# A change to a kernel

A Trainium2 kernel in raw Bass. Each change is traced through the code before it is run; then its result is given, and at the end why.

## The inputs

From the reference program:

~~~python
D_MODEL = 2048
BATCH = 1
SEQ = 512
DEPTH = 2
DEC_BATCH = 8
DEC_SEQ = 4
PAST_LEN = 1024
PAGE_SIZE = 128
N_A_LAYERS = DEPTH // 2
N_B_LAYERS = DEPTH - N_A_LAYERS
D_RNN = (D_MODEL * 5) // 4
LRU_BLOCK = 256
N_LRU_BLOCKS = D_RNN // LRU_BLOCK
CONV_W = 4
LRU_C = 8.0
HEAD_DIM = 128
N_HEADS = D_MODEL // HEAD_DIM
KV_HEADS = 4
GROUP = N_HEADS // KV_HEADS
ATT_WIDTH = N_HEADS * HEAD_DIM
KV_WIDTH = KV_HEADS * HEAD_DIM
Q_BLOCK = 128
LOGIT_BIAS_INIT = -8.0
EPS = 1e-6
kernel_name = "yoco_rglru_stickbreaking_step"
~~~

The reference program's inputs, by name, type and shape:

~~~text
x_prompt: float32 [1, 512, 2048]
x_sample: float32 [8, 4, 2048]
cache_k: float32 [80, 128, 4, 128]
cache_v: float32 [80, 128, 4, 128]
state_conv: float32 [8, 1, 3, 2560]
state_h: float32 [8, 1, 2560]
page_table: int32 [8, 8]
g_pre: float32 [2, 2048]
g_post: float32 [2, 2048]
a_w_in: float32 [1, 2048, 5120]
a_conv_w: float32 [1, 4, 2560]
a_conv_b: float32 [1, 2560]
a_w_r: float32 [1, 10, 256, 256]
a_b_r: float32 [1, 2560]
a_w_i: float32 [1, 10, 256, 256]
a_b_i: float32 [1, 2560]
a_lambda: float32 [1, 2560]
a_w_out: float32 [1, 2560, 2048]
kv_norm: float32 [2048]
w_k: float32 [2048, 512]
w_v: float32 [2048, 512]
b_w_in: float32 [1, 2048, 4096]
b_logit: float32 [1, 16]
b_w_out: float32 [1, 2048, 2048]
~~~

## The kernel

This version passes the check below. Parts that the changes do not touch are left out, as marked.

~~~python
from contextlib import ExitStack
import concourse.bass as bass
from concourse import mybir
F32 = mybir.dt.float32
F32R = mybir.dt.float32r
BF16 = mybir.dt.bfloat16
I32 = mybir.dt.int32
ALU = mybir.AluOpType
ACT = mybir.ActivationFunctionType
P = 128
D = 2048
KD = D // P
# ... lines 13 to 16 left out
HALF = TOK // 2
RNN = 2560
KR = RNN // P
# ... lines 20 to 25 left out
NH, NKV, GRP = 16, 4, 4
# ... lines 27 to 36 left out
G_PRE0, G_PRE1, G_POST0, G_POST1, G_KV = range(5)
# ... lines 38 to 44 left out
B_FULL, B_SPLIT = KD - 6, 6
# ... lines 46 to 51 left out
E_FULL, E_SPLIT = KD - 6, 6
EH0 = E0 + 2 * E_FULL
H_UNITS = 4 * E_SPLIT
UNITS = EH0 + H_UNITS
# ... lines 56 to 58 left out
SQ3 = B_FULL + 2 * B_SPLIT
SE0 = SD0 + 2 * NKV + 2 * NH
SH0 = SE0 + E_FULL
RESIDUAL_AT = [2 * E_SPLIT + 2 + o * 9 // KD for o in range(KD)]
# ... lines 63 to 80 left out
        self.eng, self.sem, self.origin, self.local = eng, sem, 0, 0
    def done(self, ins):
        ins.then_inc(self.sem, 1)
        self.local += 1
        self.eng.wait_ge(self.sem, self.origin + self.local)
# ... lines 86 to 91 left out
def build(nc, a, out):
    ctx = ExitStack()
    with ctx:
        def sem(name):
            return ctx.enter_context(nc.semaphore(name))
# ... lines 97 to 107 left out
        Y, Y_AT = sb("Y", [P, KR, TOK])
        raw, _ = sb("raw", [P, 2, UT, P])
        WS, _ = sb("WS", [P, 2, 2, UT, P], F32R)
        GW, GW_AT = sb("GW", [P, 2, 2, BLK])
        GWS, GWS_AT = sb("GWS", [P, 2, 2, 2, BLK], F32R)
        T, T_AT = sb("T", [P, 12, 572])
        RS, _ = sb("RS", [P, TOK])
        CH, CH_AT = sb("CH", [P, KR, CROWS])
        C8, _ = sb("C8", [P, 2, KR])
        SM, _ = sb("SM", [P, 8, KR])
        GN, _ = sb("GN", [P, KD, 5])
        SO, SO_AT = sb("SO", [P, KR, SCOLS])
        IDN, _ = sb("IDN", [P, P])
        ONE, _ = sb("ONE", [P, P])
        TRI, _ = sb("TRI", [P, 2, P], F32R)
        HIDE, _ = sb("HIDE", [P, 2 * P], BF16)
        IDR, _ = sb("IDR", [P, P], BF16)
        BIAS, _ = sb("BIAS", [P, NH])
        QS, _ = sb("QS", [P, NH * NS + GRP * NT])
        KST, _ = sb("KST", [P, NKV, NS])
        VST, _ = sb("VST", [P, KVW])
        PT, _ = sb("PT", [1, NB * NPAGE], I32)
        KVP = [sb("KVP0", [P, 4, SEQ], F32R, offset=GWS_AT)[0], sb("KVP1", [P, 4, SEQ], F32R, offset=Y_AT + KD * TOK * 4)[0]]
        KPG = [sb("KPG0", [P, 4, KVW], offset=GWS_AT)[0], sb("KPG1", [P, 4, KVW], offset=U_AT + 2 * KD * TOK * 4)[0]]
        VPG, _ = sb("VPG", [P, 4, KVW], offset=U_AT + 2 * KD * TOK * 4 + 4 * KVW * 4)
        KPT, _ = sb("KPT", [P, 4, KVW], offset=Y_AT + KD * TOK * 4)
        WPT, _ = sb("WPT", [P, 2, SEQ], offset=GW_AT)
        RUN, _ = sb("RUN", [P, SEQ], offset=CH_AT)
        NEW, _ = sb("NEW", [P, KR * SCOLS], offset=SO_AT)
        YO, _ = sb("YO", [P, 3, D], offset=U_AT)
# ... lines 138 to 141 left out
        WSX, _ = sb("WSX", [P, 2, 2, UT, P], F32R, offset=U_AT + 32 * TOK * 4)
        NRM, _ = sb("NRM", [P, 3, TOK], offset=U_AT + 32 * TOK * 4)
        SSQ, _ = sb("SSQ", [P, 4, 5])
        RT, _ = sb("RT", [P, 5, 5])
# ... lines 146 to 149 left out
        PS = ctx.enter_context(nc.psum_tensor("PS", [P, 2, 2, 512], F32))
# ... lines 151 to 156 left out
        x_back = [sem(f"x_back{n}") for n in range(4)]
# ... lines 158 to 177 left out
        q_high = sem("q_high")
        q_low = sem("q_low")
        sgb_ready = sem("sgb_ready")
        silu_done = sem("silu_done")
        qk_done = sem("qk_done")
        z_abs = sem("z_abs")
        z_out = sem("z_out")
        l_ready = sem("l_ready")
        sp_ready = sem("sp_ready")
        logs_ready = sem("logs_ready")
        sp_high = sem("sp_high")
        sp_low = sem("sp_low")
        later_done = sem("later_done")
        arg_ready = sem("arg_ready")
        rest_done = sem("rest_done")
        at_exp = sem("at_exp")
        at_high = sem("at_high")
        at_low = sem("at_low")
        pv_done = sem("pv_done")
        o_out = sem("o_out")
# ... lines 198 to 203 stand in the diff
        half_in = [sem("half_in0"), sem("half_in1")]
        keys_in = [sem("keys_in0"), sem("keys_in1")]
        values_in = sem("values_in")
        last_values_in = sem("last_values_in")
        kp_t = sem("kp_t")
        kp_even = sem("kp_even")
        kp_odd = sem("kp_odd")
        kp_used = sem("kp_used")
        d_mask = sem("d_mask")
        d_cleared = sem("d_cleared")
        d_rows = sem("d_rows")
        d_rows_t = sem("d_rows_t")
        d_consts = sem("d_consts")
        d_z = sem("d_z")
        d_zout = sem("d_zout")
        d_l = sem("d_l")
        d_scan = sem("d_scan")
        d_arg = sem("d_arg")
        d_exp = sem("d_exp")
        d_at = sem("d_at")
# ... lines 224 to 241 left out
        unit_done = sem("unit_done")
        strip_out = sem("strip_out")
# ... lines 244 to 252 left out
        x_sq = sem("x_sq")
# ... lines 254 to 302 left out
        HALF_COLS = (0, P, HALF - P)
        def half(h):
            return slice(h * HALF, (h + 1) * HALF)
        def split_strip(v):
            hs = v // 2
            return hs, E_FULL + hs % E_SPLIT, hs // E_SPLIT
        def b_strip(v):
            hs = v // 3
            return hs, B_FULL + hs % B_SPLIT, hs // B_SPLIT
# ... lines 312 to 335 left out
        def _(sp):
# ... lines 337 to 343 left out
            def load_unit(m, slot, src, tiles=UT, reused=True):
                if reused:
                    sp.wait_ge(w_low, m - 1)
                sp.dma_start(raw[:, slot, 0:tiles, :], src).then_inc(unit_in[slot], 16)
# ... lines 348 to 371 left out
            sp.dma_start(BIAS[:], a["b_logit"].to_broadcast([P, NH])).then_inc(bias_in, 16)
# ... lines 373 to 388 left out
            def reload(h, o):
# ... lines 390 to 392 left out
                sp.dma_start(T[:, o % 4, half(h)], xT[o][:, half(h)]).then_inc((x_back, x_back2)[h][o % 4], 16)
# ... lines 394 to 429 left out
            for o in range(KD):
                sp.wait_ge(x1_sum[0], o + 1)
                sp.wait_ge(x1_sum[1], o + 1)
                sp.dma_start(x1T[o], Y[:, o, :]).then_inc(x1_kept, 16)
# ... lines 434 to 481 left out
            with sp.Fori(1, E_FULL // 2) as i:
                load_pair_e(i)
            def reload_half(h, o):
                n = KD * h + o
                sp.wait_ge(x1_kept, 16 * KD)
                if n >= 4:
                    sp.wait_ge(y_sum, n - 3)
                else:
                    sp.wait_ge(d_out, 1)
                sp.dma_start(T[:, o % 4, half(h)], x1T[o][:, half(h)]).then_inc(x_back[o % 4], 16)
            for v in range(H_UNITS):
                hs, o, h = split_strip(v)
                u = v % 2
                if v >= 4:
                    sp.wait_ge(w_low, EH0 + v - 3)
                elif v < 2:
                    sp.wait_ge(w_low, EH0 + v - 1)
# ... lines 499 to 501 left out
                if v == 2 * E_SPLIT:
# ... lines 503 to 521 left out
        def _(pool):
# ... lines 523 to 543 left out
            def fold(of, m, slot, gain):
                pool.wait_ge(unit_in[slot], of * 8 + 16 * (m // 2 + 1 - RING2))
                g = GN[:, slot * UT:(slot + 1) * UT, gain:gain + 1].to_broadcast([P, UT, P])
                pool.tensor_tensor(raw[:, slot], raw[:, slot], g, ALU.mult).then_inc(w_fold, 1)
            def fold_first(n):
# ... lines 549 to 553 left out
                g = GN[:, n % 2 * UT:(n % 2 + 1) * UT, G_KV:G_KV + 1].to_broadcast([P, UT, P])
                pool.tensor_tensor(half_raw(v), half_raw(v), g, ALU.mult).then_inc(w_fold, 1)
            def add_square(n, par, norm_no, first):
                pool.wait_ge(x_sq, n + 1)
# ... lines 558 to 562 left out
                else:
                    pool.wait_ge(sq_sum, n)
                    ins = pool.tensor_tensor(T[:, 6, 0:TOK], T[:, 6, 0:TOK], sq, ALU.add)
# ... lines 566 to 580 left out
            def add_half_square(hs):
                cols = half(hs // B_SPLIT)
                pool.wait_ge(x_sq, B_FULL + hs + 1)
                pool.wait_ge(sq_sum, B_FULL + hs)
                pool.tensor_tensor(T[:, 6, cols], T[:, 6, cols], T[:, 4 + hs % 2, cols], ALU.add).then_inc(sq_sum, 1)
            for hs in range(2 * B_SPLIT - 2):
                if hs != B_SPLIT - 1:
                    add_half_square(hs)
# ... lines 589 to 618 left out
            for n in range(2):
                add_square(SQ3 + n, n, 3, n == 0)
            with pool.Fori(1, E_FULL // 2) as i:
                for n in range(2):
                    add_square(i * 2 + (SQ3 + n), n, 3, False)
# ... lines 624 to 627 left out
            for hs in range(2 * E_SPLIT):
                if hs % E_SPLIT == E_SPLIT - 1:
                    continue
                n = SQ3 + E_FULL + hs
                cols = half(hs // E_SPLIT)
                pool.wait_ge(x_sq, n + 1)
                pool.wait_ge(sq_sum, n)
                pool.tensor_tensor(T[:, 6, cols], T[:, 6, cols], T[:, 4 + hs % 2, cols], ALU.add).then_inc(sq_sum, 1)
# ... lines 636 to 638 left out
        def _(pe):
# ... lines 640 to 643 left out
            def unit(m, slot, s, tiles, hi_of, lo_of, first, last, wait_tile=None, at_tile=None):
                pe.wait_ge(w_low, m + 1)
                for c, kt in enumerate(tiles):
# ... lines 647 to 650 left out
                    for h in range(2):
                        cols = slice(h * HALF, (h + 1) * HALF)
                        ins = three_pass(PS[:, s % 2, h, 0:HALF], WS[:, slot, 0, c, :], WS[:, slot, 1, c, :],
                                         U[:, hi_of(kt), cols], U[:, lo_of(kt), cols],
                                         first and c == 0, last and c == len(tiles) - 1)
                ins.then_inc(unit_done, 1)
# ... lines 657 to 664 left out
            for t in range(KD):
                ins = pe.transpose(PS[:, 1, 0, t * 5:(t + 1) * 5], grow[:, t * P:(t + 1) * P], IDN[0:5, 0:5])
# ... lines 667 to 684 left out
            def first_tile(kt, strips=(0, 1)):
# ... lines 686 to 692 left out
                for s in strips:
                    for h in range(2):
                        cols = slice(h * HALF, (h + 1) * HALF)
                        ins = three_pass(PS[:, s, h, 0:HALF], w[:, s, 0, kt % UT, :], w[:, s, 1, kt % UT, :],
                                         U[:, kt, cols], U[:, KD + kt, cols], kt == 0, kt == KD - 1)
                    if kt % UT == UT - 1:
                        ins.then_inc(unit_done, 1)
# ... lines 700 to 712 left out
            def norm_sums(k, acc):
                for h in range(2):
                    ins = pe.matmul(Z[:, 0, h, 0:HALF], ONE[:], acc[:, h * HALF:(h + 1) * HALF], start=True, stop=True)
                ins.then_inc(ms_done, 1)
            def block_a(i, first):
                for s in range(2 if first else 0, 4):
                    pe.wait_ge(strip_out, i * 4 + (s - 1))
# ... lines 720 to 725 left out
                for o in range(2):
                    for g in range(2):
# ... lines 728 to 730 left out
                        for k in range(2):
                            for h in range(2):
                                cols = slice(h * HALF, (h + 1) * HALF)
                                ins = three_pass(Z[:, g, h, 0:HALF], GWS[:, 0, g, k, o * P:(o + 1) * P],
# ... lines 735 to 740 left out
            def pair_b(i, at_end=None):
                for s in range(2):
                    pe.wait_ge(strip_out, i * 2 + (SB0 + s - 1))
# ... lines 744 to 752 left out
            for n, (s, u) in enumerate(B_FIRST):
                if u == 0:
                    pe.wait_ge(strip_out, SB0 + s - 1)
# ... lines 756 to 768 left out
            def half_unit_b(v):
                hs, o, h = b_strip(v)
                u = v % 3
                pe.wait_ge(w_low, BH0 + v + 1)
                if u == 0:
                    pe.wait_ge(strip_out, SBH0 + hs - 1)
                parts = half_parts(v)
                for c in range(B_TILES[u]):
                    kt = u * UT + c
                    ins = three_pass(PS[:, o % 2, h, 0:HALF], parts[:, 0, c, :], parts[:, 1, c, :],
                                     U[:, y_slot(kt, 0), half(h)], U[:, y_slot(kt, 1), half(h)], kt == 0, kt == KR - 1)
                ins.then_inc(unit_done, 1)
            def token_sums(z, h, last, squares):
                for n, row in enumerate((6, 4 + last)):
                    if n:
                        pe.wait_ge(x_sq, squares)
                    for t, c in enumerate(HALF_COLS):
                        ins = pe.matmul(z[:, t:t + 1], T[:, row, h * HALF + c:h * HALF + c + P], ONE[:, 0:1],
# ... lines 787 to 795 left out
            def first_spread(h):
                pe.wait_ge(diag_ready, 2 + h)
                pe.matmul(Z[:, 1, 1, 0:HALF], ONE[:], T[:, 7, half(h)], start=True, stop=True).then_inc(ms_done, 1)
            def square_sum(h, o):
                pe.wait_ge(x1_sq[h], o + 1)
                pe.matmul(Z[:, 0, h, 0:HALF], ONE[:], T[:, 4 + o % 2, half(h)], start=o == 0, stop=o == KD - 1,
# ... lines 802 to 810 left out
            def first_head(h, kt, s):
# ... lines 812 to 814 left out
                return three_pass(PS[:, s, h, 0:HALF], parts[:, 0, c, :], parts[:, 1, c, :], U[:, x_hi(kt), half(h)],
                                  U[:, x_lo(kt), half(h)], kt == 0, kt == KD - 1)
# ... lines 817 to 832 left out
            for kt in range(KD):
                for s in range(2):
                    if kt == 0:
                        pe.wait_ge(strip_out, SD0 - 1 + s)
                    ins = first_head(1, kt, s)
                    if kt % UT == UT - 1:
                        ins.then_inc(unit_done, 1)
# ... lines 840 to 887 left out
            def turn_kv(k, which):
                if k == 0:
                    pe.wait_ge(kv_scaled, which + 1)
                else:
                    pe.wait_ge(strip_out, SD0 + HEAD_STRIPS * k + which + 1)
# ... lines 893 to 989 left out
            def new_scores():
                pe.wait_ge(strip_out, SD0 + HEAD_STRIPS * NKV)
# ... lines 992 to 1024 left out
            for n in range(4, D_UNITS):
# ... lines 1026 to 1029 left out
                if n % 2 == 0:
                    pe.wait_ge(strip_out, SD0 + n // 2 - 1)
# ... lines 1032 to 1042 left out
            def first_half(u, h, at_tile=None):
                pe.wait_ge(w_low, E0 + u + 1)
                if u == 0:
                    if h == 0:
                        pe.wait_ge(strip_out, SE0 - 1)
                    else:
                        pe.wait_ge(y2_new, 1)
                cols = slice(h * HALF, (h + 1) * HALF)
                for c in range(UT):
# ... lines 1052 to 1055 left out
                    ins = three_pass(PS[:, 0, h, 0:HALF], WS[:, u, 0, c, :], WS[:, u, 1, c, :], U[:, x_hi(kt), cols],
                                     U[:, x_lo(kt), cols], kt == 0, kt == KD - 1)
                if h == 1:
                    ins.then_inc(unit_done, 1)
            weights_turn(NHALF - 1)
            sums_turn(0)
            first_half(0, 0, lambda c: values(NHALF - 1) if c == 5 else None)
            first_half(1, 0, lambda c: sums_turn(1) if c == 4 else None)
            for u in range(2):
                first_half(u, 1)
            def pair_e(i, first):
                for s in range(2 if first else 0, 4):
                    if s % 2 == 0:
                        pe.wait_ge(strip_out, i * 2 + (SE0 + s // 2 - 1))
                    unit(i * 4 + (E0 + s), s % 2, s // 2, range(s % 2 * UT, (s % 2 + 1) * UT), x_hi, x_lo,
                         s % 2 == 0, s % 2 == 1)
            pair_e(0, True)
            with pe.Fori(1, E_FULL // 2) as i:
                pair_e(i, False)
            def half_unit(v):
                hs, o, h = split_strip(v)
                u = v % 2
                pe.wait_ge(w_low, EH0 + v + 1)
                if u == 0:
                    pe.wait_ge(strip_out, SH0 + hs - 1)
                parts = half_parts(v)
                for c in range(UT):
                    kt = u * UT + c
                    ins = three_pass(PS[:, o % 2, h, 0:HALF], parts[:, 0, c, :], parts[:, 1, c, :],
                                     U[:, x_hi(kt), half(h)], U[:, x_lo(kt), half(h)], kt == 0, kt == KD - 1)
                ins.then_inc(unit_done, 1)
            def half_sums(h):
                pe.wait_ge(sq_sum, SQ3 + E_FULL + E_SPLIT * (h + 1) - 1)
                token_sums(Z[:, 0, 0], h, (2 * E_SPLIT - 1) % 2, SQ3 + E_FULL + E_SPLIT * (h + 1))
            def half_spread(h):
                pe.wait_ge(diag_ready, 4 + h)
                pe.matmul(Z[:, 0, 1, 0:HALF], ONE[:], T[:, 7, 0:HALF], start=True, stop=True).then_inc(ms_done, 1)
            def turn_out(h, o):
                n = KD * h + o
                pe.wait_ge(y_sum, n + 1)
                if n >= 2:
                    pe.wait_ge(yt_out, n - 1)
                for t in range(2):
                    c = (2 * h + t) * P
                    ins = pe.transpose(Z[:, 1, o % 2, t * P:(t + 1) * P], Y[:, o, c:c + P], IDN[:])
                if h == 1:
                    ins = pe.transpose(Z[0:NS, 0, o % 2, 0:P], Y[:, o, SEQ:TOK], IDN[:])
                ins.then_inc(yt_done, 1)
            for v in range(H_UNITS):
                half_unit(v)
                if v == 2 * E_SPLIT:
                    half_sums(0)
                if v == 2 * E_SPLIT + 1:
# ... lines 1109 to 1120 left out
        def _(act):
            def high(m, slot, n, tiles=UT, done=None, folded=False):
                act.wait_ge(unit_done, m - 1 if done is None else done)
# ... lines 1124 to 1127 left out
                nc.scalar.activation(WS[:, slot, 0, 0:tiles, :], raw[:, slot, 0:tiles, :], ACT.Copy).then_inc(w_high, 1)
# ... lines 1129 to 1135 left out
            def square_x(c, t):
# ... lines 1137 to 1140 left out
                nc.scalar.activation(T[0:rows, 4 + n % 2, 0:4 * P], xin[0:rows, t, c * 4 * P:(c + 1) * 4 * P], ACT.Square,
                                     accum_out=SSQ[0:rows, c, t:t + 1]).then_inc(ssq_done, 1)
            def x_split(f):
                act.wait_ge(x_out, f + 1)
                nc.scalar.activation(U[:, f, :], T[:, f % 4, 0:TOK], ACT.Copy,
                                     scale=GN[:, f, G_PRE0:G_PRE0 + 1]).then_inc(x_high, 1)
            def first_split(m):
                if m < 4:
                    act.wait_ge(unit_in[m % 2], 16 * (m // 2 + 1))
                    nc.scalar.activation((WS, WSX)[m // 2][:, m % 2, 0], raw[:, m % 2], ACT.Copy).then_inc(w_high, 1)
# ... lines 1151 to 1175 left out
            nc.scalar.activation(SM[:, 1, :], SM[:, 0, :], ACT.Exp, scale=-1.0).then_inc(lam_abs, 1)
            def chain_decay(i):
# ... lines 1178 to 1180 left out
                for j in range(2):
                    nc.scalar.activation(T[:, 8 + j, 0:TOK], T[:, 4 + j, 0:TOK], ACT.Tanh,
                                         scale=C8[:, 1, bass.ds(i * 2 + j, 1)]).then_inc(decay, 1)
                for j in range(2):
                    nc.scalar.activation(T[:, 4 + j, 0:TOK], T[:, 4 + j, 0:TOK], ACT.Exp,
                                         scale=C8[:, 0, bass.ds(i * 2 + j, 1)]).then_inc(decay, 1)
# ... lines 1187 to 1190 left out
            def sigmoid_gate(i, j):
                act.wait_ge(strip_out, i * 4 + (3 + j))
                nc.scalar.activation(T[:, j, SW:SW + TOK], Y[:, bass.ds(i * 2 + j, 1), :].rearrange("p o n -> p (o n)"),
                                     ACT.Sigmoid).then_inc(sg_ready, 1)
            def y_split(kt):
                act.wait_ge(y_done, kt + 1)
                if kt >= 2:
                    act.wait_ge(unit_done, A_UNITS - 1 if kt < 2 + UT else A_UNITS)
                if kt >= 2 + KD:
                    act.wait_ge(gates_done, 4 * NBLK)
                nc.scalar.activation(U[:, y_slot(kt, 0), :], Y[:, kt, :], ACT.Copy).then_inc(y_high, 1)
            def block_a(i, first, last=False):
                for s in range(8):
# ... lines 1204 to 1209 left out
                    if s == 1:
# ... lines 1211 to 1213 left out
                        nc.scalar.activation(GWS[:, 0], GW[:], ACT.Copy).then_inc(gw_high, 1)
                    if s == 2 and not first:
                        chain_root(i - 1)
                    if s in (3, 5):
                        j = (s - 3) // 2
                        act.wait_ge(xc_ready, i * 2 + (j + 1))
                        nc.scalar.activation(U[:, 32 + 2 * j, :], T[:, 2 + j, 0:TOK], ACT.Copy).then_inc(xc_high, 1)
# ... lines 1221 to 1231 left out
                for o in range(2):
                    for g in range(2):
                        act.wait_ge(gates_done, i * 4 + (2 * o + g + 1))
                        nc.scalar.activation(
                            T[:, 4 + 2 * g + o, 0:TOK].rearrange("p (a n) -> p a n", a=2), Z[:, g, :, 0:HALF],
# ... lines 1237 to 1247 left out
            def square(n, par, src):
                if not isinstance(n, int) or n >= 2:
                    act.wait_ge(sq_sum, n - 1)
                nc.scalar.activation(T[:, 4 + par, 0:TOK], src, ACT.Square).then_inc(x_sq, 1)
            def pair_b(i, first):
                for n in range(6):
# ... lines 1254 to 1261 left out
                    if n == (5 if first else 4):
                        act.wait_ge(strip_out, i * 2 + (SB0 + 1))
                        square(i * 2, 0, y_one(Y[:, bass.ds(i * 2, 1), :]))
                act.wait_ge(strip_out, i * 2 + (SB0 + 2))
                square(i * 2 + 1, 1, y_one(Y[:, bass.ds(i * 2 + 1, 1), :]))
# ... lines 1267 to 1269 left out
            def half_high_b(v):
                if v < 2:
                    act.wait_ge(unit_done, BH0 + v - 1)
                elif v >= 4:
                    act.wait_ge(unit_done, BH0 + v - 3)
# ... lines 1275 to 1280 left out
                nc.scalar.activation(half_parts(v)[:, 0, 0:b_tiles(v)], half_raw(v)[:, 0:b_tiles(v)], ACT.Copy).then_inc(w_high, 1)
            def half_square_b(hs):
                o, h = b_strip(3 * hs)[1:]
                act.wait_ge(strip_out, SBH0 + hs + 1)
                act.wait_ge(sq_sum, B_FULL + hs - 1)
                nc.scalar.activation(T[:, 4 + hs % 2, half(h)], Y[:, o, half(h)], ACT.Square).then_inc(x_sq, 1)
# ... lines 1287 to 1289 left out
            def x1_split(h, o):
                act.wait_ge(x1_sum[h], o + 1)
                nc.scalar.activation(U[:, o, half(h)], Y[:, o, half(h)], ACT.Copy).then_inc(x1_high[h], 1)
# ... lines 1293 to 1296 left out
                nc.scalar.activation(T[:, 4 + o % 2, half(h)], Y[:, o, half(h)], ACT.Square).then_inc(x1_sq[h], 1)
# ... lines 1298 to 1312 left out
            for o in range(KD):
                x1_split(1, o)
                if o in (UT - 2, UT):
# ... lines 1316 to 1318 left out
                    nc.scalar.activation(T[:, 6 + which, half(0)], PS[:, which, 0, 0:HALF], ACT.Copy)
                if o == UT + 1:
                    high(D0 + 4, 0, 0, done=D0 + 1, folded=True)
            for which in range(2):
                act.wait_ge(unit_done, D0 + 3 + which)
                act.wait_ge(ms_done, 4 + which)
                nc.scalar.activation(T[:, 6 + which, half(1)], PS[:, which, 1, 0:HALF], ACT.Copy).then_inc(strip_out, 1)
            high(D0 + 5, 1, 0, done=D0 + 3, folded=True)
            root2()
            def exp_logits(k, g, s):
# ... lines 1329 to 1334 left out
                nc.scalar.activation(T[:, 1, q], Z[:, 0, s % 2, q], ACT.Abs, scale=SCALE, bias=bias).then_inc(z_abs, 1)
                nc.scalar.activation(T[:, 0, q], Z[:, 0, s % 2, q], ACT.Identity, scale=SCALE, bias=bias).then_inc(z_out, 1)
                act.wait_ge(z_abs, n + 1)
                steps.done(nc.scalar.activation(T[:, 1, q], T[:, 1, q], ACT.Exp, scale=-1.0))
# ... lines 1339 to 1346 left out
            def at_split(k, g, s):
# ... lines 1348 to 1352 left out
                nc.scalar.activation(U[:, 38, q], T[:, 4, q], ACT.Copy).then_inc(at_high, 1)
            def sp_split(k, g, s):
# ... lines 1355 to 1361 left out
                nc.scalar.activation(U[:, 36, q], T[:, 2, q], ACT.Copy).then_inc(sp_high, 1)
            def turned(k, which):
# ... lines 1364 to 1366 left out
                nc.scalar.activation(T[:, 9 + which, 0:SEQ], Z[:, 0, 0, :], ACT.Copy)
                small = VST[0:NS, k * DH:(k + 1) * DH] if which else T[0:NS, 11, 0:DH]
                nc.scalar.activation(small, Z[0:NS, 0, 1, 0:P], ACT.Copy).then_inc(kv_t_out, 1)
            def v_split(k):
# ... lines 1371 to 1373 left out
                nc.scalar.activation(KVP[k % 2][:, 2, :], T[:, 10, 0:SEQ], ACT.Copy).then_inc(v_high, 1)
            def k_split(k):
# ... lines 1376 to 1379 left out
                else:
                    act.wait_ge(strip_out, SD0 + HEAD_STRIPS * k + 1)
                if k >= 2:
                    act.wait_ge(qk_done, 16 * (k - 1))
                nc.scalar.activation(KVP[k % 2][:, 0, :], T[:, 6, 0:SEQ], ACT.Copy).then_inc(k_high, 1)
            def q_split(i, k, g):
                act.wait_ge(strip_out, SD0 + i + 1)
                if k or g >= 2:
                    act.wait_ge(qk_done, k * 16 + 4 * (g - 1))
                nc.scalar.activation(U[:, 32 + 2 * (g % 2), 0:SEQ], T[:, 5, 0:SEQ], ACT.Copy).then_inc(q_high, 1)
            def gate_sigmoid(i, k, g):
                n = GATES.index((k, g))
                act.wait_ge(strip_out, SD0 + i + 1)
                if n:
                    act.wait_ge(silu_done, n)
                src = T[:, 6, 0:TOK] if g else Y[:, k * GRP, :]
                nc.scalar.activation(T[:, 8, 0:TOK], src, ACT.Sigmoid).then_inc(sgb_ready, 1)
# ... lines 1397 to 1409 left out
            def key_copy(c):
# ... lines 1411 to 1415 left out
                nc.scalar.activation(KPT[:, c % 4, :], KT, ACT.Copy).then_inc(kp_even, 1)
            def one_plus_exp(src, tile):
                steps.done(nc.scalar.activation(tile, src, ACT.Abs))
                steps.done(nc.scalar.activation(tile, tile, ACT.Exp, scale=-1.0))
# ... lines 1420 to 1434 left out
            def weight_copy(e, rows=P):
# ... lines 1436 to 1440 left out
                nc.scalar.activation(WPT[0:rows, e % 2, :], WT[0:rows], ACT.Copy).then_inc(d_wt_out, 1)
            def sums_copy(h):
                act.wait_ge(d_pv, 9 * h + 9)
                nc.scalar.activation(OE[h], OS, ACT.Copy).then_inc(d_sums, 1)
            def y2_split(o):
                act.wait_ge(unit_done, E0 - 1 if o < UT else E0)
                act.wait_ge(silu_done, GATES.index((o // GRP, o % GRP)) + 1)
                nc.scalar.activation(U[:, o, 0:SEQ], Y[:, o, 0:SEQ], ACT.Copy).then_inc(y2_high, 1)
# ... lines 1449 to 1508 left out
                weight_copy(event(j))
            gate_sigmoid(D_UNITS // 2 - 1, NKV - 1, GRP - 1)
            high(E0 + 1, 1, (E0 + 1) // 2 - RING2)
            for o in range(UT, KD):
                y2_split(o)
                if o == 10:
                    sums_copy(1)
            act.wait_ge(d_out, 1)
            nc.scalar.activation(U[:, 0:KD, SEQ:TOK], Y[:, 0:KD, SEQ:TOK], ACT.Copy).then_inc(y2_new_high, 1)
            def pair_e(i, first, last):
                for s in range(4):
                    if not (first and s == 0) and not (last and s == 3):
                        high(i * 4 + (E0 + s + 1), (s + 1) % 2, i * 2 + ((E0 + s + 1) // 2 - RING2))
                    if s == 3:
                        act.wait_ge(strip_out, i * 2 + (SE0 + 1))
                        square(i * 2 + SQ3, 0, y_one(Y[:, bass.ds(i * 2, 1), :]))
                act.wait_ge(strip_out, i * 2 + (SE0 + 2))
                square(i * 2 + (SQ3 + 1), 1, y_one(Y[:, bass.ds(i * 2 + 1, 1), :]))
            pair_e(0, True, False)
            with act.Fori(1, E_FULL // 2) as i:
# ... lines 1529 to 1537 stand in the diff
            def stage(h, o):
                act.wait_ge(yt_done, KD * h + o + 1)
                cols = slice(o * P, (o + 1) * P)
                if h == 1:
                    nc.scalar.activation(YO[0:NS, 2, cols], Z[0:NS, 0, o % 2, 0:P], ACT.Copy)
                nc.scalar.activation((YO0, YO)[h][:, 0:2, cols], Z[:, 1, o % 2, 0:2 * P].rearrange("p (t n) -> p t n", t=2),
                                     ACT.Copy).then_inc(yt_out, 1)
            def half_high(v):
                if v >= 4:
                    act.wait_ge(unit_done, EH0 + v - 3)
                elif v < 2:
                    act.wait_ge(unit_done, EH0 + v - 1)
                if v // 2 % 2:
                    act.wait_ge(half_in[v % 2], 16 * (v // 4 + 1))
                else:
                    act.wait_ge(unit_in[v % 2], 16 * (EH0 // 2 - RING2 + v // 4 + 1))
                nc.scalar.activation(half_parts(v)[:, 0], half_raw(v), ACT.Copy).then_inc(w_high, 1)
            half_high(1)
            for v in range(H_UNITS):
                if v + 2 < H_UNITS:
                    half_high(v + 2)
                if v and v % 2 == 0:
# ... lines 1560 to 1565 stand in the diff
            half_square(2 * E_SPLIT - 1)
            for o in range(KD):
                if RESIDUAL_AT[o] + 3 >= H_UNITS:
                    stage(0, o)
            half_root(1)
            for o in range(KD):
                stage(1, o)
        @block.vector
        def _(dve):
            steps = Steps(dve, dve_step)
            V = nc.vector
            def low(m, slot, tiles=UT):
                dve.wait_ge(w_high, m + 1)
                V.tensor_tensor(WS[:, slot, 1, 0:tiles, :], raw[:, slot, 0:tiles, :],
                                WS[:, slot, 0, 0:tiles, :].bitcast(F32), ALU.subtract).then_inc(w_low, 1)
            V.memset(SSQ[:], 0.0).then_inc(ssq_clear, 1)
            dve.wait_ge(rows_t, 1)
            V.tensor_copy(GN[:], PS[:, 1, 0, 0:5 * KD].rearrange("p (t c) -> p t c", c=5)).then_inc(rows_c, 1)
            def first_rest(m):
                dve.wait_ge(w_high, m + 1)
                ws = (WS, WSX)[m // 2 % 2] if m < 4 else WS
# ... lines 1587 to 1600 left out
            def x_rest(f):
                dve.wait_ge(x_high, f + 1)
                V.scalar_tensor_tensor(U[:, KD + f, :], T[:, f % 4, 0:TOK], GN[:, f, G_PRE0:G_PRE0 + 1],
                                       U[:, f, :].bitcast(F32), ALU.mult, ALU.subtract).then_inc(x_low, 1)
            ms, y, r, t = (RT[:, n, :] for n in range(4))
            for f in range(KD):
# ... lines 1607 to 1611 left out
                if f == KD - 2:
                    dve.wait_ge(ssq_done, 20)
                    steps.done(V.tensor_tensor(SSQ[:, 0:2, :], SSQ[:, 0:2, :], SSQ[:, 2:4, :], ALU.add))
                    steps.done(V.tensor_tensor(ms, SSQ[:, 0, :], SSQ[:, 1, :], ALU.add))
                    V.tensor_scalar(ms, ms, 1.0 / D, EPS, ALU.mult, ALU.add).then_inc(ms_out, 1)
# ... lines 1617 to 1620 left out
            steps.done(V.tensor_scalar(t, t, -0.5, 1.5, ALU.mult, ALU.add))
# ... lines 1622 to 1627 left out
            steps.done(V.tensor_copy(RS[:], z_flat(0)))
# ... lines 1629 to 1631 left out
            def norm2():
# ... lines 1633 to 1635 left out
                V.tensor_scalar(halves(ms), Z[:, 0, :, 0:HALF], 1.0 / D, EPS, ALU.mult, ALU.add).then_inc(ms_out, 1)
                low(D0 + 5, 1)
                dve.wait_ge(ms_root, 4)
                steps.done(V.reciprocal(RS[:], y))
                steps.done(V.tensor_tensor(t, RS[:], RS[:], ALU.mult))
                steps.done(V.tensor_tensor(t, t, ms, ALU.mult))
                steps.done(V.tensor_scalar(t, t, -0.5, 1.5, ALU.mult, ALU.add))
                steps.done(V.tensor_tensor(RS[:], RS[:], t, ALU.mult))
            def y_tile(i, j):
                return Y[:, bass.ds(i * 2 + j, 1), :].rearrange("p o n -> p (o n)")
            def param(i, j, row):
                return CH[:, bass.ds(i * 2 + j, 1), row]
            def branch(i, j):
                xp, xc = T[:, j, :], T[:, 2 + j, 0:TOK]
                ps = PS[:, j % 2]
                dve.wait_ge(unit_done, 3 + j if isinstance(i, int) and i == 0 else i * 8 + 2 * (j + 1))
                V.tensor_tensor(xp[:, SW:SW + HALF], ps[:, 0, 0:HALF], RS[:, 0:HALF], ALU.mult)
                V.tensor_tensor(xp[:, SW + HALF:XPS], ps[:, 1, 0:SEQ - HALF], RS[:, HALF:SEQ], ALU.mult)
# ... lines 1654 to 1656 left out
                ins = V.tensor_tensor(smp[:, :, SW:SW + NT],
                                      ps[:, 1, SEQ - HALF:HALF].rearrange("p (b t) -> p b t", t=NT),
                                      RS[:, SEQ:TOK].rearrange("p (b t) -> p b t", t=NT), ALU.mult)
                ins.then_inc(strip_out, 1)
                dve.wait_ge(strip_out, i * 4 + (j + 1))
                xcs = xc[:, SEQ:TOK].rearrange("p (b t) -> p b t", t=NT)
                V.tensor_scalar(xc[:, 0:SEQ], xp[:, 0:SEQ], param(i, j, 0), param(i, j, ROW_CB), ALU.mult, ALU.add)
                steps.done(V.tensor_scalar(xcs, smp[:, :, 0:NT], param(i, j, 0), param(i, j, ROW_CB), ALU.mult, ALU.add))
                for k in range(1, CW):
                    V.scalar_tensor_tensor(xc[:, 0:SEQ], xp[:, k:k + SEQ], param(i, j, k), xc[:, 0:SEQ], ALU.mult, ALU.add)
                    ins = V.scalar_tensor_tensor(xcs, smp[:, :, k:k + NT], param(i, j, k), xcs, ALU.mult, ALU.add)
# ... lines 1668 to 1674 left out
            def out_gate(i, j):
                dve.wait_ge(unit_done, i * 8 + (4 + 2 * (j + 1)))
                V.tensor_tensor(halves(y_tile(i, j)), PS[:, j % 2, :, 0:HALF], halves(RS[:]), ALU.mult).then_inc(strip_out, 1)
# ... lines 1678 to 1684 left out
            def one_minus_a2(i):
                dve.wait_ge(decay, i * 4 + 4)
                for j in range(2):
# ... lines 1688 to 1690 left out
                    V.scalar_tensor_tensor(q, q, 1.0, T[:, 8 + j, 0:TOK], ALU.add, ALU.mult).then_inc(q_ready, 1)
            def recur(i, j):
# ... lines 1693 to 1700 left out
                steps.done(V.tensor_tensor(b0, b0, SM[:, 5, 0:NB], ALU.add))
                steps.done(V.tensor_tensor_scan(h, av, b, 0.0, ALU.mult, ALU.add))
# ... lines 1703 to 1706 left out
            def decay_rates():
                dve.wait_ge(lam_abs, 1)
                e, s_, s2, q = (SM[:, n, :] for n in (1, 2, 3, 4))
                steps.done(V.tensor_scalar(s_, e, 2.0, None, ALU.add))
# ... lines 1711 to 1714 left out
                for n in (17, 15, 13, 11, 9, 7, 5, 3):
                    steps.done(V.scalar_tensor_tensor(q, q, 1.0 / n, s2, ALU.add, ALU.mult))
                steps.done(V.scalar_tensor_tensor(q, q, 1.0, s_, ALU.add, ALU.mult))
                steps.done(V.tensor_scalar(s2, CH[:, :, ROW_LAM], -1.0, 0.0, ALU.mult, ALU.max))
                steps.done(V.scalar_tensor_tensor(s_, q, 2.0, s2, ALU.mult, ALU.add))
                steps.done(V.tensor_scalar(C8[:, 0, :], s_, -LRU_C, None, ALU.mult))
                steps.done(V.tensor_scalar(C8[:, 1, :], s_, LRU_C, None, ALU.mult))
            def y_rest(kt):
                dve.wait_ge(y_high, kt + 1)
                V.tensor_tensor(U[:, y_slot(kt, 1), :], Y[:, kt, :], U[:, y_slot(kt, 0), :].bitcast(F32),
# ... lines 1725 to 1780 left out
            def out_tile(of, m, n, par):
                dve.wait_ge(unit_done, m)
                V.tensor_copy(halves(y_one(Y[:, bass.ds(of + n, 1), :])), PS[:, par, :, 0:HALF]).then_inc(strip_out, 1)
# ... lines 1784 to 1809 left out
            def half_out_b(hs):
                o, h = b_strip(3 * hs)[1:]
                dve.wait_ge(unit_done, BH0 + 3 * hs + 3)
                V.tensor_copy(Y[:, o, half(h)], PS[:, o % 2, h, 0:HALF]).then_inc(strip_out, 1)
            def first_norm(h):
                hms, hy, hr, ht = (RT[:, n, 0:3] for n in range(4))
                dve.wait_ge(ms_done, 2 + 2 * h)
                V.tensor_scalar(hms, Z[:, 1, 0, 0:3], 1.0 / D, EPS, ALU.mult, ALU.add).then_inc(ms_out, 1)
# ... lines 1818 to 1821 left out
                steps.done(V.tensor_scalar(ht, ht, -0.5, 1.5, ALU.mult, ALU.add))
                steps.done(V.tensor_tensor(hr, hr, ht, ALU.mult))
                diag = T[:, 7, half(h)]
                for n in range(2):
                    V.tensor_scalar(diag[:, n * P:(n + 1) * P], IDN[:], hr[:, n:n + 1], None, ALU.mult)
                V.tensor_scalar(diag[:, 2 * P:HALF], IDN[:, P - HALF % P:P], hr[:, 2:3], None, ALU.mult).then_inc(diag_ready, 1)
            def first_scale(h):
                dve.wait_ge(ms_done, 3 + 2 * h)
                steps.done(V.tensor_copy(RS[:, half(h)], Z[:, 1, 1, 0:HALF]))
            def x1_tile(h, o):
                y = Y[:, o, half(h)]
                steps.done(V.scalar_tensor_tensor(y, y, GN[:, o, G_POST0:G_POST0 + 1], RS[:, half(h)], ALU.mult, ALU.mult))
                dve.wait_ge((x_back, x_back2)[h][o % 4], 16 * (o // 4 + 1))
                V.tensor_tensor(y, y, T[:, o % 4, half(h)], ALU.add).then_inc(x1_sum[h], 1)
            def x1_rest(h, o):
                dve.wait_ge(x1_high[h], o + 1)
                V.tensor_tensor(U[:, KD + o, half(h)], Y[:, o, half(h)], U[:, o, half(h)].bitcast(F32), ALU.subtract).then_inc(x1_low[h], 1)
# ... lines 1839 to 1868 left out
            for which in range(2):
                dve.wait_ge(strip_out, SD0 + 1 + which)
                V.tensor_tensor(T[:, 6 + which, 0:TOK], T[:, 6 + which, 0:TOK], RS[:], ALU.mult).then_inc(kv_scaled, 1)
# ... lines 1872 to 1874 left out
            def softplus(k, g, s):
# ... lines 1876 to 1879 left out
                V.scalar_tensor_tensor(T[:, 2, q], T[:, 0, q], 0.0, T[:, 1, q], ALU.max, ALU.add).then_inc(sp_ready, 1)
# ... lines 1881 to 1896 left out
            def head_out(k, g):
                dve.wait_ge(pv_done, k * 16 + 4 * g + 4)
                y = Y[:, k * GRP + g, 0:SEQ]
# ... lines 1900 to 1903 left out
            def strip(i):
                kind, k, g = STRIPS[i]
                ps = PS[:, i % 2]
                dve.wait_ge(unit_done, D0 + 2 * i + 2)
                if kind == "q":
                    V.tensor_tensor(T[:, 5, 0:HALF], ps[:, 0, 0:HALF], RS[:, 0:HALF], ALU.mult)
                    V.tensor_tensor(T[:, 5, HALF:SEQ], ps[:, 1, 0:SEQ - HALF], RS[:, HALF:SEQ], ALU.mult)
                    qs = QS[:, k * P:(k + 1) * P].rearrange("p (b g t) -> p b g t", b=NB, g=GRP)[:, :, g, :]
                    V.tensor_tensor(qs, ps[:, 1, SEQ - HALF:HALF].rearrange("p (b t) -> p b t", t=NT),
                                    RS[:, SEQ:TOK].rearrange("p (b t) -> p b t", t=NT), ALU.mult).then_inc(strip_out, 1)
                    return
                if kind == "gate":
# ... lines 1916 to 1918 left out
                    to = T[:, 6, 0:TOK] if g else Y[:, k * GRP, :]
# ... lines 1920 to 1923 left out
                V.tensor_tensor(halves(to), ps[:, :, 0:HALF], halves(RS[:]), ALU.mult).then_inc(strip_out, 1)
                if kind == "k":
                    dve.wait_ge(strip_out, SD0 + i + 1)
                    steps.done(V.tensor_copy(KST[:, k, :], T[:, 6, SEQ:TOK]))
            def silu(k, g):
                n = GATES.index((k, g))
                dve.wait_ge(sgb_ready, n + 1)
                y = Y[:, k * GRP + g, :]
# ... lines 1932 to 1966 left out
            def new_rows():
                dve.wait_ge(d_mask, 1)
                for n in range(2):
                    ins = V.tensor_copy(ROWS[0:1].rearrange("p (k n g t) -> p n k g t", k=NKV, n=2, g=GRP)[:, n],
                                        BIAS[0:1, :].rearrange("p (k g) -> p k g", g=GRP).unsqueeze(3).to_broadcast([1, NKV, GRP, NT]))
                ins.then_inc(d_rows, 1)
            def new_logits():
# ... lines 1974 to 1977 left out
                V.tensor_scalar(new_z, SC[:, 0:NS], SCALE, LBIAS, ALU.mult, ALU.add).then_inc(d_zout, 1)
            def new_tokens():
                earlier = LATER.unsqueeze(1).to_broadcast([P, NB, NT])
# ... lines 1981 to 1983 left out
                steps.done(V.scalar_tensor_tensor(new_sp, new_z, 0.0, new_l, ALU.max, ALU.add))
# ... lines 1985 to 1987 left out
                for t in range(NT - 2, -1, -1):
                    steps.done(V.tensor_tensor(later_[:, :, t], later_[:, :, t + 1], sp_[:, :, t + 1], ALU.add))
                V.tensor_tensor(new_sum, later_[:, :, 0], sp_[:, :, 0], ALU.add)
                V.tensor_tensor(new_arg, new_rest, new_later, ALU.subtract).then_inc(d_arg, 1)
            def new_weights():
                earlier = LATER.unsqueeze(1).to_broadcast([P, NB, NT])
# ... lines 1994 to 1996 left out
            def logits(j):
# ... lines 1998 to 2000 left out
                V.tensor_scalar(DZ[j % 2], SC, SCALE, LBIAS, ALU.mult, ALU.add).then_inc(d_zout, 1)
            def run_sums(j):
# ... lines 2003 to 2006 left out
                steps.done(V.scalar_tensor_tensor(DL[j % 2], DZ[j % 2], 0.0, DL[j % 2], ALU.max, ALU.add))
                last = by_sequence(DL[j % 2], 4)[:, :, PAGE - 1]
                carry = new_sum[:, j // 2:j // 2 + 4] if j % 8 == 0 else by_sequence(DI[(j - 1) % 2], 4)[:, :, 0]
                steps.done(V.tensor_tensor(last, last, carry, ALU.add))
                V.tensor_tensor_scan(DI[j % 2][:, ::-1], RUN[:, ::-1], DL[j % 2][:, ::-1], 0.0, ALU.mult, ALU.add).then_inc(d_scan, 1)
                dve.wait_ge(d_scan, j + 1)
                V.tensor_tensor(DZ[j % 2], DZ[j % 2], DI[j % 2], ALU.subtract).then_inc(d_arg, 1)
            def y2_rest(o):
                dve.wait_ge(y2_high, o + 1)
                V.tensor_tensor(U[:, KD + o, 0:SEQ], Y[:, o, 0:SEQ], U[:, o, 0:SEQ].bitcast(F32), ALU.subtract).then_inc(y2_low, 1)
# ... lines 2017 to 2071 left out
            for h in range(2):
                dve.wait_ge(silu_done, NH)
                dve.wait_ge(d_turned, h + 1)
                for k in range(NKV):
                    n0 = SEQ + 4 * h * NT
                    y = Y[:, k * GRP:(k + 1) * GRP, n0:n0 + 4 * NT].rearrange("p g (b t) -> p g b t", t=NT)
                    o = (KT, SC)[h].rearrange("p (b k r) -> p k b r", b=4, k=NKV)[:, k, :, 0:GRP * NT]
                    ins = V.tensor_tensor(y, y, o.rearrange("p b (g t) -> p g b t", t=NT), ALU.mult)
            ins.then_inc(d_out, 1)
            dve.wait_ge(d_out, 1)
            dve.wait_ge(y2_new_high, 1)
            V.tensor_tensor(U[:, KD:2 * KD, SEQ:TOK], Y[:, 0:KD, SEQ:TOK], U[:, 0:KD, SEQ:TOK].bitcast(F32),
                            ALU.subtract).then_inc(y2_new, 1)
            def pair_e(i, first, last):
                for s in range(4):
                    if not (first and s == 0) and not (last and s == 3):
                        low(i * 4 + (E0 + s + 1), (s + 1) % 2)
                    if s == 2:
                        out_tile(i * 2, i * 4 + (E0 + 2), 0, 0)
                out_tile(i * 2, i * 4 + (E0 + 4), 1, 1)
            pair_e(0, True, False)
            with dve.Fori(1, E_FULL // 2) as i:
                pair_e(i, False, False)
# ... lines 2095 to 2101 stand in the diff
                V.tensor_scalar(hms, Z[:, 0, 0, 0:3], 1.0 / D, EPS, ALU.mult, ALU.add).then_inc(ms_out, 1)
                dve.wait_ge(ms_root, 5 + h)
                steps.done(V.reciprocal(hr, hy))
                steps.done(V.tensor_tensor(ht, hr, hr, ALU.mult))
                steps.done(V.tensor_tensor(ht, ht, hms, ALU.mult))
                steps.done(V.tensor_scalar(ht, ht, -0.5, 1.5, ALU.mult, ALU.add))
                steps.done(V.tensor_tensor(hr, hr, ht, ALU.mult))
                for n in range(2):
                    V.tensor_scalar(T[:, 7, n * P:(n + 1) * P], IDN[:], hr[:, n:n + 1], None, ALU.mult)
                V.tensor_scalar(T[:, 7, 2 * P:HALF], IDN[:, P - HALF % P:P], hr[:, 2:3], None, ALU.mult).then_inc(diag_ready, 1)
            def half_scale(h):
                dve.wait_ge(ms_done, 7 + 2 * h)
                steps.done(V.tensor_copy(RS[:, half(h)], Z[:, 0, 1, 0:HALF]))
            def half_residual(h, o):
                y = Y[:, o, half(h)]
                steps.done(V.scalar_tensor_tensor(y, y, GN[:, o, G_POST1:G_POST1 + 1], RS[:, half(h)], ALU.mult, ALU.mult))
                dve.wait_ge(x_back[o % 4], 16 * (5 + 4 * h + o // 4))
                V.tensor_tensor(y, y, T[:, o % 4, half(h)], ALU.add).then_inc(y_sum, 1)
            def half_low(v):
                dve.wait_ge(w_high, EH0 + v + 1)
                parts = half_parts(v)
                V.tensor_tensor(parts[:, 1], half_raw(v), parts[:, 0].bitcast(F32), ALU.subtract).then_inc(w_low, 1)
            half_low(1)
            for v in range(H_UNITS):
                if v + 2 < H_UNITS:
                    half_low(v + 2)
                if v and v % 2 == 0:
                    half_out(v // 2 - 1)
                if v == 2 * E_SPLIT + 1:
                    half_norm(0)
                if v == 2 * E_SPLIT + 2:
                    half_scale(0)
                for o in range(KD):
                    if RESIDUAL_AT[o] == v:
                        half_residual(0, o)
# ... lines 2137 to 2144 stand in the diff
_OUTS = [(1, SEQ, D), (NB, NT, D), (1, 1, SW, RNN), (1, 1, RNN), (1, SEQ, NKV, DH), (1, SEQ, NKV, DH),
         (NB, 1, SW, RNN), (NB, 1, RNN), (NB, NT, NKV, DH), (NB, NT, NKV, DH)]
def kernel(**inputs):
    import numpy as _np
    import concourse.bacc as _bacc
    from concourse import mybir as _mybir
    from concourse.bass_utils import run_bass_kernel_spmd as _run
    nc = _bacc.Bacc("TRN2", target_bir_lowering=False, num_devices=1)
    arrays, ins = {}, {}
    for name in _INS:
        x = _np.ascontiguousarray(inputs[name])
        arrays[f"in_{name}_dram"] = x
        ins[name] = nc.dram_tensor(f"in_{name}_dram", x.shape, _mybir.dt.from_np(x.dtype), kind="ExternalInput").ap()
    outs = [nc.dram_tensor(f"out_{i}_dram", shape, _mybir.dt.float32, kind="ExternalOutput").ap()
            for i, shape in enumerate(_OUTS)]
    build(nc, ins, outs)
    r = _run(nc, [arrays], core_ids=[0])
    return tuple(r.results[0][f"out_{i}_dram"] for i in range(len(_OUTS)))
~~~

## The check

Each version is built for the chip and then run in the instruction-level simulator with its race detector on. The run must end, and the outputs must be finite and agree with the reference within bounds. A version can fail by a data race, a semaphore race, a deadlock, NaN or inf, wrong values, a read of memory that it has not written, or a refusal by the build. The simulator fills memory that was never written with NaN and refuses most reads of bytes that still belong to an earlier tile.

## Change 1, to the kernel above

~~~diff
--- before.py
+++ after.py
@@ -198,6 +198,7 @@
         y2_high = sem("y2_high")
         y2_low = sem("y2_low")
         y_sum = sem("y_sum")
+        y_scaled = sem("y_scaled")
         yt_done = sem("yt_done")
         yt_out = sem("yt_out")
         first_stored = sem("first_stored")
@@ -1529,9 +1530,17 @@
                 pair_e(i, False, False)
             def half_square(hs):
                 o, h = split_strip(2 * hs)[1:]
-                act.wait_ge(strip_out, SH0 + hs + 1)
                 act.wait_ge(sq_sum, SQ3 + E_FULL + hs - 1)
-                nc.scalar.activation(T[:, 4 + hs % 2, half(h)], Y[:, o, half(h)], ACT.Square).then_inc(x_sq, 1)
+                if h == 0:
+                    act.wait_ge(strip_out, SH0 + hs + 1)
+                    src = Y[:, o, half(0)]
+                else:
+                    act.wait_ge(unit_done, EH0 + 2 * hs + 2)
+                    src = PS[:, o % 2, 1, 0:HALF]
+                nc.scalar.activation(T[:, 4 + hs % 2, half(h)], src, ACT.Square).then_inc(x_sq, 1)
+            def scale_full(o):
+                nc.scalar.activation(Y[:, o, half(1)], Y[:, o, half(1)], ACT.Copy,
+                                     scale=GN[:, o, G_POST1:G_POST1 + 1]).then_inc(y_scaled, 1)
             def half_root(h):
                 act.wait_ge(ms_out, 5 + h)
                 nc.scalar.activation(RT[:, 1, 0:3], RT[:, 0, 0:3], ACT.Sqrt).then_inc(ms_root, 1)
@@ -1560,6 +1569,10 @@
                     half_square(v // 2 - 1)
                 if v == 2 * E_SPLIT + 1:
                     half_root(0)
+                if 2 * E_SPLIT <= v < 2 * E_SPLIT + E_FULL:
+                    if v == 2 * E_SPLIT:
+                        act.wait_ge(strip_out, SH0)
+                    scale_full(v - 2 * E_SPLIT)
                 for o in range(KD):
                     if RESIDUAL_AT[o] + 3 == v:
                         stage(0, o)
@@ -2095,7 +2108,12 @@
             def half_out(hs):
                 o, h = split_strip(2 * hs)[1:]
                 dve.wait_ge(unit_done, EH0 + 2 * hs + 2)
-                V.tensor_copy(Y[:, o, half(h)], PS[:, o % 2, h, 0:HALF]).then_inc(strip_out, 1)
+                if h == 0:
+                    V.tensor_copy(Y[:, o, half(0)], PS[:, o % 2, 0, 0:HALF]).then_inc(strip_out, 1)
+                else:
+                    dve.wait_ge(x_sq, SQ3 + E_FULL + hs + 1)
+                    V.tensor_scalar(Y[:, o, half(1)], PS[:, o % 2, 1, 0:HALF], GN[:, o, G_POST1:G_POST1 + 1], None,
+                                    ALU.mult).then_inc(strip_out, 1)
             def half_norm(h):
                 hms, hy, hr, ht = (RT[:, n, 0:3] for n in range(4))
                 dve.wait_ge(ms_done, 6 + 2 * h)
@@ -2137,8 +2155,22 @@
             half_out(2 * E_SPLIT - 1)
             half_norm(1)
             half_scale(1)
-            for o in range(KD):
-                half_residual(1, o)
+            dve.wait_ge(y_scaled, E_FULL)
+            def last_scale(o, n):
+                y = Y[:, o:o + n, half(1)]
+                steps.done(V.tensor_tensor(y, y, RS[:, half(1)].unsqueeze(1).to_broadcast([P, n, HALF]), ALU.mult))
+            def last_residual(o):
+                for r in range(o, o + 2):
+                    dve.wait_ge(x_back[r % 4], 16 * (9 + r // 4))
+                y = Y[:, o:o + 2, half(1)]
+                V.tensor_tensor(y, y, T[:, o % 4:o % 4 + 2, half(1)], ALU.add).then_inc(y_sum, 2)
+            for o in (0, 2):
+                last_scale(o, 2)
+                last_residual(o)
+            for o in range(4, KD, 4):
+                last_scale(o, 4)
+                last_residual(o)
+                last_residual(o + 2)
 _INS = ["x_prompt", "x_sample", "cache_k", "cache_v", "state_conv", "state_h", "page_table", "g_pre", "g_post",
         "a_w_in", "a_conv_w", "a_conv_b", "a_w_r", "a_b_r", "a_w_i", "a_b_i", "a_lambda", "a_w_out", "kv_norm",
         "w_k", "w_v", "b_w_in", "b_logit", "b_w_out"]
~~~

### Trace

1. The diff in order.
 - New semaphore `y_scaled`.
 - ACT `half_square(hs)`: for h=1 the source becomes `PS[:, o % 2, 1, 0:HALF]`, and the `strip_out` wait becomes a `unit_done` wait.
 - New ACT `scale_full(o)`: in-place multiply of `Y[:, o, half(1)]` by a `GN` column.
 - ACT loop: `scale_full(v - 12)` for v=12..21, after a `strip_out` wait at v=12.
 - DVE `half_out`: for h=1 it waits on `x_sq` and writes `Y` scaled by `GN`.
 - DVE tail: `half_residual(1, o)` is replaced by `last_scale` and `last_residual`, with `y_sum` raised by 2.

2. Constants: KD=16, E_FULL=10, E_SPLIT=6, H_UNITS=24. hs runs 0..11, h=hs//6, o=10+hs%6. HALF is 272 (SEQ 512 plus 8·4 new tokens, halved). `half(1)` is columns 272..543.

3. PSUM. `PS` is [P,2,2,512] F32, so each (o%2, h) is one 2 KiB bank. hs=6 uses o=10, bank (0,1); hs=7 bank (1,1); hs=8 bank (0,1) again. Can ACT and DVE read one bank together? The Trainium skill's PSUM page says even two reads on a bank and quadrant collide. ACT reads after `act.wait_ge(unit_done, EH0 + 2 * hs + 2)`. DVE reads after that same value and `dve.wait_ge(x_sq, SQ3 + E_FULL + hs + 1)`, the count that this square's completion raises. So ACT goes first, then DVE.

4. Can PE overwrite bank (0,1) under the ACT read? hs=8 starts behind `pe.wait_ge(strip_out, SH0 + hs - 1)` = SH0+7, which is `half_out(6)` done, itself after the square of hs=6. At the last reuse, hs=11 (bank (1,1)) waits SH0+10, `half_out(9)`, the previous user of (1,1). Meanwhile ACT may read the other bank while PE fills this one. Closed. The ACT square of hs=8 against `half_out(6)` on the same bank is ordered through PE's same wait and `unit_done`.

5. Deadlock between ACT and DVE: DVE at v now waits for ACT at the same v. At v=14, ACT does `half_high(16)` then `half_square(6)`; it needs unit_done EH0+14 and sq_sum SQ3+E_FULL+5. Pool supplies hs 0..4, five increments, so the count is reached. For hs=7, sq_sum +6 is needed; Pool skips hs=5, and its own hs=6 waits for +6, so that increment must come from `token_sums` on PE, whose end is left out; its wait values are unchanged by the diff. What else does ACT wait for before that point? Stages at `RESIDUAL_AT[o] + 3 == v`, which start at v=17 and need DVE residuals three trips earlier. `half_root(0)` at 13 needs `half_norm(0)`, at DVE's 13. ACT never needs a DVE step later than its own position. `half_square(11)` stands after the loop on ACT and needs unit_done EH0+24. No cycle appears.

6. `scale_full`, o=0..9 at v=12..21. Who wrote `Y[:, o, half(1)]`? DVE `out_tile`, the full strips, complete at strip_out SH0 = SE0+10, which is waited. Were the squares over unscaled values taken first? ACT's `square` for these strips is earlier on the same queue, and `half_square(5)` at v=12 waits sq_sum SQ3+E_FULL+4, beyond all of them. Does anything else touch those bytes then? `half_residual(0, o)` uses columns 0..271; `turn_out(0, o)` reads columns 0..255. `turn_out(1, o)` waits `y_sum` at least 17. Disjoint or later.

7. Values. o<10 is scaled by `scale_full`; o=10..15 by `half_out`, each once. Both use `G_POST1` for the same o. The h=1 squares of split strips come from PSUM, unscaled, so the mean square is unchanged. `last_scale` multiplies by `RS` once. Product y·g·rs plus residual equals the old formula apart from rounding order.

8. The removed `strip_out` wait: formerly it linked `half_out(11)` to ACT, PE and back to DVE by `ms_done`. Now that link is gone for the DVE write `Y[:, 15, half(1)]`, which `last_scale` reads. Is it a same-engine read-after-write without a semaphore? The Trainium skill's VectorE page warns that DRAIN does not make this safe. Between the two stand `half_norm(1)` with several `steps.done` and `half_scale(1)` ending in `steps.done`. Each waits for the completion of a DVE instruction issued after `half_out(11)`; the queue is strict FIFO by the same skill. Several instructions lie between, and the waits cover the write.

9. ACT-written tiles: `dve.wait_ge(y_scaled, E_FULL)` is 10, and ten calls are made. `RS[:, half(1)]` is complete by `half_scale`'s step. `last_scale` is closed by its own step before `last_residual` reads.

10. `last_residual(o)`: waits for r=o, o+1 at 16·(9 + r//4), matching the old 5+4·1+o//4. T slots are o%4 = 0 or 2, two wide, inside rows 0..3. Calls: o=0,2 then 4,6,8,10,12,14; eight times 2 gives 16, y_sum ends at 32 as before.

11. Reloads: o=4 is n=20, needing y_sum 17; after residual(0) it is 18. o=5 needs 18, so both go. o=6 needs 19, met at 20. `last_residual(4)` waits only for reloads of o=4,5, unlocked by residual(0). Last: o=15, n=31, needs 28; residual(10), the sixth call, gives 28. No hang, and slot o%4 is not overwritten before the add that reads it raised the count.

12. `turn_out(1, o)` waits 17+o: o=0 passes at 18, when tiles 0 and 1 are both added. Its columns 256..271 were finished by half 0. Does `last_scale(4, 4)` hit tiles being transposed? Those are at most 0..3. Fine.

13. Operand legality: `tensor_scalar` with one PSUM input and an SBUF [P,1] scalar is one PSUM tensor; output SBUF. `last_scale` uses the `unsqueeze(1).to_broadcast` form on SBUF, starting at partition 0 everywhere. ACT with a [P,1] scale from `GN` is the form `x_split` has. `then_inc(y_sum, 2)` is unusual: the skill's overview says compute semaphores step by 1. It does not state that another immediate is refused, and the waits are all at-least comparisons on one engine's counter. It remains a residual doubt.

14. Weighing: every order found is closed by a printed wait. The riskiest new access is ACT's PSUM read in `half_square` beside DVE's read of that bank, closed by `dve.wait_ge(x_sq, SQ3 + E_FULL + hs + 1)`. The increment of 2 and the left-out end of `token_sums` leave a little uncertainty. The forecast is a pass.

Verdict before the run: it passes the check (chance of passing: 87 in 100).

### Result

The version passed the check. It also gave the right result on a Trainium2 chip.

## Why change 1 passed

A near version failed with a data race:

~~~text
PsumBankConflict: PSUM bank conflict (core 0): Activation READ(PS) and the earlier DVE READ(PS) both use PSUM bank 1, partitions 0-31, and nothing orders them: the earlier instruction is DVE instruction #1724 and engine Activation is only synchronized with DVE instructions through #1714.
[cut]
~~~

From that version to this one:

~~~diff
--- before.py
+++ after.py
@@ -1080,6 +1080,4 @@
                 if u == 0:
                     pe.wait_ge(strip_out, SH0 + hs - 1)
-                    if hs >= E_SPLIT + 2:
-                        pe.wait_ge(x_sq, SQ3 + E_FULL + hs - 1)
                 parts = half_parts(v)
                 for c in range(UT):
@@ -2114,4 +2112,5 @@
                     V.tensor_copy(Y[:, o, half(0)], PS[:, o % 2, 0, 0:HALF]).then_inc(strip_out, 1)
                 else:
+                    dve.wait_ge(x_sq, SQ3 + E_FULL + hs + 1)
                     V.tensor_scalar(Y[:, o, half(1)], PS[:, o % 2, 1, 0:HALF], GN[:, o, G_POST1:G_POST1 + 1], None,
                                     ALU.mult).then_inc(strip_out, 1)
~~~

The riskiest place is the second-half strip, which two engines now read from one PSUM bank. `half_square` on ACT and `half_out` on DVE both begin on `unit_done` at `EH0 + 2 * hs + 2`, and both read `PS[:, o % 2, 1, 0:HALF]`. That count alone puts neither before the other. The added `dve.wait_ge(x_sq, SQ3 + E_FULL + hs + 1)` does: that value arrives with the square's own `then_inc(x_sq, 1)`, so DVE reads after ACT.

The near version lacked this line. Its run reports `Activation READ(PS)` and `DVE READ(PS)` on bank 1, with ACT synchronized only through DVE instruction #1714 while the read was #1724. Bank 1 fits `o % 2 == 0` with h=1, likely hs=6; the message does not name the strip.

The deciding rule is in the message and in the Trainium skill's PSUM page: two engines on one bank and quadrant collide, reads against reads included.

The same wait protects reuse. PE's `pe.wait_ge(strip_out, SH0 + hs - 1)` for hs=8 gives SH0+7, so `half_out(6)` is complete, and through it ACT's square of hs=6.

The trace in hindsight. Step 3 decided it: it found that both engines start on the same `unit_done` value, asked about two reads of one bank, and closed that with the `x_sq` wait. Step 4 carried the order on to PE's next write.

The recounts agree: RESIDUAL_AT[0] + 3 is 17, eight `last_residual` calls add 16 to reach 32, and the reload of o=15 needs 28, which the sixth call gives.



Step 5 rested partly on the left-out end of `token_sums` for the `sq_sum` increment; the run ended, so that doubt is settled for this version. Step 13's doubt over `then_inc(y_sum, 2)` is settled too: the build accepted it, and the chip run gave the right result.

To carry over. When a second engine starts reading a PSUM bank that another engine already reads after the same producer count, look for a wait that puts one read after the other's completion, because two reads of one bank and quadrant also collide.
